# A change to a kernel

A Trainium2 kernel in Tile. Each change is traced through the code before it is run; then its result is given, and at the end why.

## The inputs

From the reference program:

~~~python
D_MODEL = 1024
BATCH = 1
SEQ = 256
DEPTH = 1
DEC_BATCH = 8
DEC_SEQ = 4
PAST_LEN = 1024
PAGE_SIZE = 128
D_PLE = 256
A_GROUPS = 4
A_WIDTH = 128
A_CHUNK = 128
A_DIM = A_GROUPS * A_WIDTH
B_HEADS = 8
B_HEAD_DIM = 64
B_DIM = B_HEADS * B_HEAD_DIM
MOBA_BLOCK = 256
MOBA_TOPK = 3
Q_BLOCK = 64
D_FF = 4 * D_MODEL
IN_DIM = 2 * A_DIM + 3 * B_DIM
EPS = 1e-6
kernel_name = "hymba_gmlp_moba_decode_step"
_drawn_inputs = setup_inputs
def setup_inputs(seed: int = 0) -> dict:
    key = jax.random.key(seed)
    ks = jax.random.split(key, 24)
    n_pages = PAST_LEN // PAGE_SIZE
    n_used = DEC_BATCH * n_pages
    n_pool = n_used + (n_used + 3) // 4
    f32 = jnp.float32
    nrm = lambda k, shp, sc: jax.random.normal(k, shp, f32) * sc
    gain = lambda k, shp: 1.0 + 0.05 * jax.random.normal(k, shp, f32)
    page_table = jax.random.permutation(ks[6], n_pool)[:n_used].reshape(DEC_BATCH, n_pages).astype(jnp.int32)
    return {
        "x_prompt": nrm(ks[0], (BATCH, SEQ, D_MODEL), 1.0),
        "x_sample": nrm(ks[1], (DEC_BATCH, DEC_SEQ, D_MODEL), 1.0),
        "p_prompt": nrm(ks[2], (DEPTH, BATCH, SEQ, D_PLE), 1.0),
        "p_sample": nrm(ks[3], (DEPTH, DEC_BATCH, DEC_SEQ, D_PLE), 1.0),
        "cache_k": nrm(ks[4], (DEPTH, n_pool, PAGE_SIZE, B_HEADS, B_HEAD_DIM), 1.0),
        "cache_v": nrm(ks[5], (DEPTH, n_pool, PAGE_SIZE, B_HEADS, B_HEAD_DIM), 1.0),
        "page_table": page_table,
        "ln1": gain(ks[7], (DEPTH, D_MODEL)),
        "w_in": nrm(ks[8], (DEPTH, D_MODEL, IN_DIM), D_MODEL ** -0.5),
        "a_v_norm": gain(ks[9], (DEPTH, A_GROUPS, A_WIDTH)),
        "a_ws": nrm(ks[10], (DEPTH, A_GROUPS, A_CHUNK, A_CHUNK), A_CHUNK ** -0.5),
        "a_bs": gain(ks[11], (DEPTH, A_GROUPS, A_CHUNK)),
        "q_norm": gain(ks[12], (DEPTH, B_HEAD_DIM)),
        "k_norm": gain(ks[13], (DEPTH, B_HEAD_DIM)),
        "w_out": nrm(ks[14], (DEPTH, A_DIM + B_DIM, D_MODEL), (A_DIM + B_DIM) ** -0.5),
        "ln2": gain(ks[15], (DEPTH, D_MODEL)),
        "w_up": nrm(ks[16], (DEPTH, D_MODEL, D_FF), D_MODEL ** -0.5),
        "w_down": nrm(ks[17], (DEPTH, D_FF, D_MODEL), D_FF ** -0.5),
        "ln3": gain(ks[18], (DEPTH, D_MODEL)),
        "w_ple_gate": nrm(ks[19], (DEPTH, D_MODEL, D_MODEL), D_MODEL ** -0.5),
        "w_ple_proj": nrm(ks[20], (DEPTH, D_PLE, D_MODEL), D_PLE ** -0.5),
        "ple_norm": gain(ks[21], (DEPTH, D_MODEL)),
    }
def setup_inputs(seed=0):
    import zlib
    import numpy as np
    out = dict(_drawn_inputs(seed))
    spreads = {}
    factors = {'a_bs': 2.705, 'q_norm': 8.0, 'ln3': 8.0, 'ple_norm': 3.587}
    for name, (base, spread) in spreads.items():
        noise = np.random.default_rng([zlib.crc32(name.encode()), seed]).standard_normal(out[name].shape)
        drawn = base * np.exp(spread * noise) if base else spread * noise
        out[name] = __import__('jax').numpy.asarray(drawn.astype(out[name].dtype))
    for name, factor in factors.items():
        out[name] = (out[name] * factor).astype(out[name].dtype)
    return out
~~~

## The kernel

This version passes the check below.

~~~python
from contextlib import ExitStack
import concourse.bass as bass
import concourse.tile as tile
from concourse import mybir
from concourse._compat import with_exitstack
F32 = mybir.dt.float32
F32R = mybir.dt.float32r
I32 = mybir.dt.int32
AF = mybir.ActivationFunctionType
OP = mybir.AluOpType
AX = mybir.AxisListType
N = 288
NP = 256
NS = 32
D = 1024
EPS = 1e-6
SCALE = 0.125
NEG = -1e30
NRAW = 4
NHI = 3
NKV = 4
NTMP = 7
NWARM = 10
NPOOL = 80
W_POOL = 32
ORDER = (
    "r w w w l w T w w T w w T w w T w w m w T w w T w T A T S G G T A s G G T w T w A T A w P w T T T T E w w w w E"
).split()
PLE = [4 + i for i, t in enumerate([t for t in ORDER if t in "wE"]) if t == "E"]
@with_exitstack
def tile_decode_step(ctx: ExitStack, tc: tile.TileContext, w, xT, pT, kT, vP, pt, vec, const, aws, abd, abs_,
                     y_o, k_o, vp_o, vs_o, s_o):
    nc = tc.nc
    pe, act, dve, pool, sp = nc.tensor, nc.scalar, nc.vector, nc.gpsimd, nc.sync
    sb = ctx.enter_context(tc.tile_pool(name="sb", bufs=1))
    ps = ctx.enter_context(tc.tile_pool(name="ps", bufs=1, space=bass.MemoryType.PSUM))
    uid = [0]
    def stile(shape, tag, bufs=1, dt=F32):
        uid[0] += 1
        return sb.tile(shape, dt, name=f"{tag}_{uid[0]}", tag=tag, bufs=bufs)
    def ptile(tag, bufs):
        uid[0] += 1
        return ps.tile([128, 512], F32, name=f"{tag}_{uid[0]}", tag=tag, bufs=bufs)
    def mm_ps():
        return ptile("mm", 3)
    def misc_ps():
        return ptile("misc", 3)
    def s_ps():
        return ptile("S", 2)
    def tmp():
        return stile([128, N], "tmp", NTMP)
    pt_sb = stile([1, 64], "pt", dt=I32)
    vec_sb = stile([128, 38], "vec")
    cst = stile([128, 732], "const")
    aws_sb = stile([128, 4, 128], "aws")
    abd_sb = stile([NS, 4, NS], "abd")
    abs_sb = stile([128, 4, 128], "abs")
    ones = stile([128, 128], "ones")
    eps = stile([128, 1], "eps")
    pool.dma_start(pt_sb, pt)
    dve.tensor_scalar(pt_sb, pt_sb, NPOOL - 1, 0, op0=OP.min, op1=OP.max)
    sp.dma_start(vec_sb, vec)
    dve.memset(ones, 1.0)
    dve.memset(eps, EPS)
    first = stile([128, 1], "first")
    act.activation(first, eps, AF.Abs_reciprocal_sqrt)
    heps = stile([128, 1], "heps")
    dve.memset(heps, -0.5 * EPS)
    ln1 = lambda k: vec_sb[:, k:k + 1]
    ln2 = lambda k: vec_sb[:, 8 + k:9 + k]
    ln3 = lambda k: vec_sb[:, 16 + k:17 + k]
    plen = lambda k: vec_sb[:, 24 + k:25 + k]
    avn = lambda k: vec_sb[:, 32 + k:33 + k]
    qng = vec_sb[:, 36:37]
    kng = vec_sb[:, 37:38]
    ident = cst[:, 0:128]
    cmask = cst[:, 128:384]
    blk = cst[:, 384:512]
    omask = cst[:, 512:576]
    hmask = cst[:, 576:584]
    sel = cst[:, 584:600]
    iota = cst[:, 600:604]
    tri = cst[:, 604:732]
    h = stile([128, 8, N], "h")
    early = stile([128, 8 * N], "e")
    Qbd = stile([128, 4 * N], "T6")
    pool.memset(Qbd, 0.0)
    Qb = Qbd[:, :1024].rearrange("p (j b q h) -> p j b q h", j=4, b=8, q=4, h=8)
    NW = w.shape[0]
    raw, hi, lo = {}, {}, {}
    def load_w(c, parts=1):
        raw[c] = stile([128, 1024], "raw", NRAW)
        n = 1024 // parts
        for i in range(parts):
            (pool if 6 <= c < W_POOL else sp).dma_start(raw[c][:, n * i:n * i + n], w[c][:, n * i:n * i + n])
    def split_hi(c, a=0, b=1024):
        if a == 0:
            hi[c] = stile([128, 1024], "hi", NHI, F32R)
        act.activation(hi[c][:, a:b], raw[c][:, a:b], AF.Copy)
    def split_lo(c, a=0, b=1024):
        if a == 0:
            lo[c] = stile([128, 1024], "lo", NHI, F32R)
        dve.tensor_tensor(lo[c][:, a:b], raw[c][:, a:b], hi[c][:, a:b].bitcast(F32), OP.subtract)
    kvt, pages = {}, {}
    def load_page(t, i):
        if i == 0:
            kvt[t] = stile([128, 4096], "kv", NKV)
        g, kind, n = t // 8, (t // 4) % 2, t % 4
        idx = (4 * g + i // 2) * 8 + 2 * n + i % 2
        if idx // 4 not in pages:
            pages[idx // 4] = nc.values_load_multi_w_load_instructions(
                pt_sb[0:1, idx // 4 * 4:idx // 4 * 4 + 4], (sp.engine,), min_val=0, max_val=NPOOL - 1,
                skip_runtime_bounds_check_because="the table is clamped to the pool on the chip")[1]
        src = (vP if kind else kT)[bass.ds(pages[idx // 4][idx % 4], 1)].rearrange("o p f -> p (o f)")
        sp.dma_start(kvt[t][:, 512 * i:512 * (i + 1)], src)
    cur = {"w": 4, "page": 0, "used": 0, "split": 4, "wn": 0, "pe": 0.0}
    def pump():
        while cur["w"] < min(cur["split"] + NRAW, NW):
            load_w(cur["w"])
            cur["w"] += 1
        while cur["page"] < min(8 * (cur["used"] + NKV), 128):
            load_page(*divmod(cur["page"], 8))
            cur["page"] += 1
    pending = []
    def resume(gen):
        r = next(gen, None)
        if r is None:
            return
        if isinstance(r, tuple):
            pending.append([0, 1, cur["pe"] + r[0], gen])
        else:
            pending.append([r, 0 if r else 2, 0.0, gen])
    def due(phase):
        while True:
            q = next((q for q in pending if q[0] == 0 and q[1] == phase and q[2] <= cur["pe"]), None)
            if q is None:
                return
            pending.remove(q)
            resume(q[3])
            if phase == 1:
                due(2)
    def step(unit=None, weights=None):
        if weights is not None:
            cur["wn"] = weights
            while cur["split"] <= weights:
                split_hi(cur["split"])
                split_lo(cur["split"])
                cur["split"] += 1
        ahead = [c for c in range(cur["split"], cur["wn"] + 3) if c in raw]
        for c in ahead:
            split_hi(c)
        for q in pending:
            q[0] = max(q[0] - 1, 0)
        due(0)
        due(1)
        if unit is not None:
            resume(unit)
        for c in ahead:
            split_lo(c)
            cur["split"] = c + 1
        pump()
        due(2)
    def lacks(*names):
        return any(done.get(k, 0) < n for k, n in names)
    def need(*names):
        while lacks(*names):
            assert pending, names
            for q in list(pending):
                if q in pending:
                    pending.remove(q)
                    resume(q[3])
    def drain():
        while pending:
            for q in pending:
                q[2] = 0.0
            step()
    done = {}
    def finish(name):
        done[name] = done.get(name, 0) + 1
    def mm(out, lhsT, rhs, us, **kw):
        pe.matmul(out, lhsT=lhsT, rhs=rhs, **kw)
        cur["pe"] += us
    def tr(out, src, us=0.11):
        pe.transpose(out, src, ident)
        cur["pe"] += us
    def mm3(out, wh, wl, xh, xl, start, stop):
        cur["pe"] += 0.4
        pe.matmul(out, lhsT=wh, rhs=xh, start=start, stop=False)
        pe.matmul(out, lhsT=wh, rhs=xl, start=False, stop=False)
        pe.matmul(out, lhsT=wl, rhs=xh, start=False, stop=stop)
    def split(dh, dl, src, scale=None):
        if scale is None:
            act.activation(dh, src, AF.Copy)
            dve.tensor_tensor(dl, src, dh.bitcast(F32), OP.subtract)
        else:
            act.activation(dh, src, AF.Copy, scale=scale)
            dve.scalar_tensor_tensor(dl, src, scale, dh.bitcast(F32), OP.mult, OP.subtract)
    def stat(src, lhsT):
        p = misc_ps()
        mm(p[:, :N], lhsT, src, 0.49, start=True, stop=True)
        return p[:, :N]
    def rsqrt_act(ss, count):
        y, v, y2 = tmp(), tmp(), tmp()
        act.activation(y, ss, AF.Abs_reciprocal_sqrt, bias=eps, scale=1.0 / count)
        act.activation(v, ss, AF.Identity, bias=heps, scale=-0.5 / count)
        act.activation(y2, y, AF.Square)
        return y, v, y2
    def rsqrt_dve(r, y, v, y2):
        dve.tensor_tensor(v, v, y2, OP.mult)
        dve.scalar_tensor_tensor(r, v, 1.5, y, OP.add, OP.mult)
    def g_rstd(name, acc):
        t = rsqrt_act(stat(acc, ones), D)
        yield 0
        st[name] = stile([128, N], "rs", 2)
        rsqrt_dve(st[name], *t)
    st = {}
    def k8(c, A, B, p=None):
        p = mm_ps() if p is None else p
        for k in range(8):
            s = slice(128 * k, 128 * k + 128)
            mm3(p[:, :N], hi[c][:, s], lo[c][:, s], A[:, k], B[:, k], k == 0, k == 7)
        return p[:, :N]
    def load_x(eng, a, b):
        eng.dma_start(h[:, a:b], xT[:, a:b])
    load_x(act, 0, 1)
    load_w(0, 2)
    load_x(act, 1, 2)
    load_x(act, 2, 4)
    load_x(act, 4, 6)
    load_w(1, 2)
    load_w(2, 2)
    load_w(3, 2)
    load_x(sp, 6, 8)
    sp.dma_start(cst, const)
    Ah = stile([128, 8, N], "Ah", dt=F32R)
    Al = stile([128, 8, N], "Al", dt=F32R)
    sqx = [stile([128, 4, N], "T2"), stile([128, 4, N], "T3")]
    xacc = tmp()
    warm = misc_ps()
    for _ in range(NWARM):
        pe.matmul(warm[:, 0:128], lhsT=ones, rhs=ones, start=True, stop=True)
    qp = [s_ps(), s_ps(), mm_ps(), mm_ps()]
    for c in range(4):
        for i in range(2):
            k = 2 * c + i
            split(Ah[:, k], Al[:, k], h[:, k], ln1(k))
            split_hi(c, 512 * i, 512 * i + 512)
            split_lo(c, 512 * i, 512 * i + 512)
            for j in range(4):
                s = slice(512 * i + 128 * j, 512 * i + 128 * j + 128)
                mm3(qp[j][:, :N], hi[c][:, s], lo[c][:, s], Ah[:, k], Al[:, k], k == 0, k == 7)
        if c % 2:
            act.activation(sqx[c // 2], h[:, 2 * c - 2:2 * c + 2], AF.Square)
    pump()
    dve.tensor_tensor(sqx[0], sqx[0], sqx[1], OP.add)
    dve.tensor_tensor(sqx[0][:, 0:2], sqx[0][:, 0:2], sqx[0][:, 2:4], OP.add)
    dve.tensor_tensor(xacc, sqx[0][:, 0], sqx[0][:, 1], OP.add)
    def load_p():
        t = stile([128, 4 * N], "T5")
        p_sb = t[:, :2 * N].rearrange("p (k n) -> p k n", k=2)
        act.dma_start(p_sb, pT)
        t = stile([128, 4 * N], "T6").bitcast(F32R)
        st["p"] = [t[:, 2 * N * i:2 * N * i + 2 * N].rearrange("p (k n) -> p k n", k=2) for i in range(2)]
        split(*st["p"], p_sb)
    def u_ple(c, i):
        ph, pl = st["p"]
        ps = []
        for j in range(4):
            p = mm_ps() if j % 2 else misc_ps()
            ps.append(p)
            for k in range(2):
                s = slice(512 * k + 128 * j, 512 * k + 128 * j + 128)
                mm3(p[:, :N], hi[c][:, s], lo[c][:, s], ph[:, k], pl[:, k], k == 0, k == 1)
            if j % 2:
                if j == 3:
                    yield 1
                else:
                    due(1)
                if "e" not in st:
                    st["e"] = stile([128, 8, N], "e")
                e = st["e"]
                for jj in (j - 1, j):
                    act.activation(e[:, 4 * i + jj], ps[jj][:, :N], AF.Copy)
    def g_embed():
        acc = stile([128, N], "acc", 1)
        e = st["e"]
        act.activation(acc, e[:, 0], AF.Square)
        for m in range(1, 8):
            yield 1
            q = tmp()
            act.activation(q, e[:, m], AF.Square)
            dve.tensor_tensor(acc, acc, q, OP.add)
        yield (3.0,)
        t = rsqrt_act(stat(acc, ones), D)
        yield 0
        r = stile([128, N], "rs", 2)
        rsqrt_dve(r, *t)
        for m in range(8):
            yield 1
            dve.scalar_tensor_tensor(e[:, m], e[:, m], plen(m), r, OP.mult, OP.mult)
    def in_tile(c, name, tag):
        j = c % 4
        finish("in")
        if j == 0:
            st[name] = stile([128, 4, N], tag)
        return j, st[name][:, j]
    def u_qk(c, name, tag, g):
        p = qp[c][:, :N] if c < 4 else k8(c, Ah, Al, misc_ps() if c == 5 else None)
        yield 1
        j, dst = in_tile(c, name, tag)
        dve.tensor_tensor(dst, p, st["r1"], OP.mult)
        sq = tmp()
        act.activation(sq, dst, AF.Square)
        yield (3.3 if c < 2 else 6.4 if c < 4 else 6,)
        t = rsqrt_act(stat(sq, blk), 64)
        yield 0
        r = tmp()
        rsqrt_dve(r, *t)
        dve.scalar_tensor_tensor(dst, dst, g, r, OP.mult, OP.mult)
        finish(name)
        if name == "q":
            for hh in range(2):
                pp = slice(64 * hh, 64 * hh + 64)
                src = dst[pp, NP:N].rearrange("p (b q) -> p b q", b=8)
                if hh:
                    act.activation(Qb[pp, j, :, :, 2 * j + hh], src, AF.Copy)
                else:
                    dve.tensor_copy(Qb[pp, j, :, :, 2 * j + hh], src)
    def nat(src, dst_p, dst_s):
        p = misc_ps()
        for c in range(2):
            tr(p[:, 128 * c:128 * c + 128], src[:, 128 * c:128 * c + 128])
        tr(p[0:NS, 256:384], src[:, NP:N])
        act.activation(dst_p, p[:, 0:256].rearrange("p (c f) -> p c f", c=2), AF.Copy)
        act.activation(dst_s, p[0:NS, 256:384], AF.Copy)
    vn_p = stile([128, 2, 512], "vnp")
    vn_s = stile([NS, 512], "vns")
    def u_v(c):
        p = k8(c, Ah, Al)
        yield 1
        j, dst = in_tile(c, "v", "T4")
        dve.tensor_tensor(dst, p, st["r1"], OP.mult)
        yield (2.0,)
        f = slice(128 * j, 128 * j + 128)
        nat(dst, vn_p[:, :, f], vn_s[:, f])
        finish("v")
    def u_a(c):
        p = k8(c, Ah, Al)
        yield 1
        j, dst = in_tile(c, "a", "T1")
        dve.tensor_tensor(dst, p, st["r1"], OP.mult)
        act.activation(dst, dst, AF.Gelu_apprx_tanh)
        sq = early[:, 384 * j:384 * j + N]
        act.activation(sq, dst, AF.Square)
        st[f"sq{j}"] = sq
        if j < 3:
            return
        for i in range(2):
            yield (2.5,)
            ts = [rsqrt_act(stat(st[f"sq{j}"], ones), 128) for j in (2 * i, 2 * i + 1)]
            yield 0
            for j in (2 * i, 2 * i + 1):
                r = tmp()
                rsqrt_dve(r, *ts[j % 2])
                dst = st["a"][:, j]
                dve.scalar_tensor_tensor(dst, dst, avn(j), r, OP.mult, OP.mult)
        for j in range(4):
            if j % 2 == 0:
                yield (3.0,)
            t = early[:, 384 * j:384 * j + 384]
            st[f"an{j}"] = t
            nat(st["a"][:, j], t[:, :256].rearrange("p (c f) -> p c f", c=2), t[0:NS, 256:384])
            finish("a")
    def u_u(c):
        p = k8(c, Ah, Al)
        yield 1
        j, dst = in_tile(c, "u", "T5")
        dve.tensor_tensor(dst, p, st["r1"], OP.mult)
        act.activation(dst, dst, AF.Gelu_apprx_tanh)
        finish("u")
    def mix():
        if "m" not in st:
            st["m"] = (stile([128, 8, N], "Ah", dt=F32R), stile([128, 8, N], "Al", dt=F32R))
        return st["m"]
    def u_g(g):
        need(("u", 4), ("a", 4))
        an = st[f"an{g}"]
        p = misc_ps()
        cur["pe"] += 1.0
        for c in range(2):
            pe.matmul(p[:, 128 * c:128 * c + 128], lhsT=an[:, 128 * c:128 * c + 128], rhs=aws_sb[:, g, :],
                      start=True, stop=True)
        pe.matmul(p[:, NP:N], lhsT=an[0:NS, 256:384], rhs=abd_sb[:, g, :], start=True, stop=True)
        yield 1
        Mh, Ml = mix()
        t = tmp()
        dve.tensor_tensor(t[:, :NP].rearrange("p (c t) -> p c t", c=2), p[:, :NP].rearrange("p (c t) -> p c t", c=2),
                          abs_sb[:, g:g + 1, :].to_broadcast([128, 2, 128]), OP.add)
        dve.tensor_tensor(t[:, NP:].rearrange("p (b t) -> p b t", b=8), p[:, NP:N].rearrange("p (b t) -> p b t", b=8),
                          abs_sb[:, g:g + 1, 0:4].to_broadcast([128, 8, 4]), OP.add)
        dve.tensor_tensor(t, t, st["u"][:, g], OP.mult)
        act.activation(Mh[:, g], t, AF.Copy)
        yield 0
        dve.tensor_tensor(Ml[:, g], t, Mh[:, g].bitcast(F32), OP.subtract)
        finish("g")
    def u_A(j):
        qn, kn = st["q"], st["k"]
        need(("q", 4), ("k", 4))
        S = [misc_ps(), misc_ps()]
        for q0, c0, n in ((0, 0, 128), (128, 256, 256)):
            for hh in range(2):
                pp = slice(64 * hh, 64 * hh + 64)
                mm(S[hh][:, c0:c0 + n], qn[pp, j, q0:q0 + 128], kn[pp, j, 0:n], 0.21, start=True, stop=True,
                   tile_position=(64 * hh, 0))
        yield 1
        mx = stile([128, 4], "pmx", 2)
        sm = stile([128, 4], "psm", 2)
        if j % 2:
            P = [early[:, 1536:1920], early[:, 1920:2304]]
        else:
            P = [stile([128, 384], "PP", 2) for _ in range(2)]
        for hh in range(2):
            for i, (a, b) in enumerate(((0, 128), (256, 512))):
                dve.tensor_tensor_reduce(P[hh][:, 128 * i:128 * i + b - a], S[hh][:, a:b], cmask[:, 256 - b + a:], 1.0,
                                         -3e38, OP.add, OP.max, mx[:, 2 * hh + i:2 * hh + i + 1])
        dve.tensor_scalar(mx, mx, -SCALE, None, op0=OP.mult)
        for hh in range(2):
            for i, (a, b) in enumerate(((0, 128), (128, 384))):
                act.activation(P[hh][:, a:b], P[hh][:, a:b], AF.Exp, bias=mx[:, 2 * hh + i:2 * hh + i + 1], scale=SCALE,
                               accum_out=sm[:, 2 * hh + i:2 * hh + i + 1])
        yield 0
        dve.reciprocal(sm, sm)
        for hh in range(2):
            for i, (a, b) in enumerate(((0, 128), (128, 384))):
                dve.tensor_scalar(P[hh][:, a:b], P[hh][:, a:b], sm[:, 2 * hh + i:2 * hh + i + 1], None, op0=OP.mult)
        yield (6.0,)
        PT = [stile([128, 384], "PPT", 4) for _ in range(2)]
        for hh in range(2):
            p = misc_ps()
            for c in range(3):
                tr(p[:, 128 * c:128 * c + 128], P[hh][:, 128 * c:128 * c + 128])
            if hh:
                dve.tensor_copy(PT[hh], p[:, 0:384])
            else:
                act.activation(PT[hh], p[:, 0:384], AF.Copy)
        yield (2.0,)
        while lacks(("v", 4), ("in", 20)):
            yield (1.0,)
        Mh, Ml = mix()
        p = misc_ps()
        for kt, n in ((0, 256), (1, 128)):
            for hh in range(2):
                f = slice(128 * j + 64 * hh, 128 * j + 64 * hh + 64)
                mm(p[64 * hh:64 * hh + 64, 256 - n:256], vn_p[:, kt, f], PT[hh][:, 256 * kt:256 * kt + n], 0.21,
                   start=kt == 0, stop=kt == 1, tile_position=(0, 64 * hh))
        yield 1
        split(Mh[:, 4 + j, :NP], Ml[:, 4 + j, :NP], p[:, 0:256])
        finish("A")
    def u_K(t):
        need(("q", 4))
        g, n = t // 8, t % 4
        kt = kvt[t].rearrange("p (b j c s) -> p b j c s", b=4, j=2, c=4)
        if n % 2 == 0:
            st[f"S{n // 2}"] = s_ps()
        S = st[f"S{n // 2}"]
        c0 = 256 * (n % 2)
        for j in range(4):
            for b in range(4):
                q0 = 256 * j + 128 * g + 32 * b
                pe.matmul(S[32 * b:32 * b + 32, c0:c0 + 256].rearrange("p (j s) -> p j s", j=2),
                          lhsT=Qbd[:, q0:q0 + 32], rhs=kt[:, b, :, j, :],
                          start=j == 0, stop=j == 3, tile_position=(0, 32 * b))
        cur["pe"] += 1.9
        if n == 3:
            need(("k", 4))
            po = misc_ps()
            for j in range(4):
                pe.matmul(po[:, 0:NS], lhsT=Qbd[:, 256 * j + 128 * g:256 * j + 128 * g + 128],
                          rhs=st["k"][:, j, NP:N], start=j == 0, stop=j == 3)
        cur["used"] += 1
        yield 1
        if n == 0:
            st["bs"] = stile([128, 4], "bs", 2)
            st["bm"] = stile([128, 5], "bm", 2)
            st["ow"] = stile([128, NS], "ow", 2)
        bs, bm, ow = st["bs"], st["bm"], st["ow"]
        dve.tensor_reduce(bs[:, n:n + 1], S[:, c0:c0 + 256], AX.X, OP.add)
        dve.tensor_reduce(bm[:, n:n + 1], S[:, c0:c0 + 256], AX.X, OP.max)
        if n < 3:
            return
        S0, S1 = st["S0"], st["S1"]
        dve.tensor_tensor(ow, po[:, 0:NS], omask[:, 32 * g:32 * g + 32], OP.add)
        dve.tensor_reduce(bm[:, 4:5], ow, AX.X, OP.max)
        P = stile([128, 4 * N], "T4" if g else "T5")
        s1 = stile([128, 8], "s1", 2)
        w4 = stile([128, 4], "w4", 2)
        b5 = stile([128, 5], "b5", 2)
        dve.tensor_reduce(s1[:, 0:1], bs, AX.X, OP.min)
        dve.scalar_tensor_tensor(w4, bs, s1[:, 0:1], iota, OP.is_le, OP.mult)
        dve.tensor_reduce(s1[:, 1:2], w4, AX.X, OP.max)
        dve.tensor_scalar(b5[:, 0:4], w4, s1[:, 1:2], NEG, op0=OP.is_equal, op1=OP.mult)
        dve.memset(b5[:, 4:5], 0.0)
        dve.tensor_tensor(bm, bm, b5, OP.add)
        dve.tensor_reduce(s1[:, 2:3], bm, AX.X, OP.max)
        dve.tensor_scalar(b5, b5, s1[:, 2:3], SCALE, op0=OP.subtract, op1=OP.mult)
        sm = stile([128, 5], "sm", 2)
        for n in range(4):
            act.activation(P[:, 256 * n:256 * n + 256], (S0, S1)[n // 2][:, 256 * (n % 2):256 * (n % 2) + 256],
                           AF.Exp, bias=b5[:, n:n + 1], scale=SCALE, accum_out=sm[:, n:n + 1])
        act.activation(P[:, 1024:1056], ow, AF.Exp, bias=b5[:, 4:5], scale=SCALE, accum_out=sm[:, 4:5])
        yield 0
        rs = stile([128, 1], "rsum", 2)
        dve.tensor_reduce(rs, sm, AX.X, OP.add)
        dve.reciprocal(rs, rs)
        st[f"rs{g}"] = rs
        yield (2.5,)
        PT = stile([128, 4 * N], "PT")
        for i in range(2):
            p = misc_ps()
            for c in range(4):
                tr(p[:, 128 * c:128 * c + 128], P[:, 512 * i + 128 * c:512 * i + 128 * c + 128])
            if i:
                dve.tensor_copy(PT[:, 512 * i:512 * i + 512], p)
            else:
                act.activation(PT[:, 512 * i:512 * i + 512], p, AF.Copy)
        p = misc_ps()
        tr(p[0:NS, 0:128], P[:, 1024:1056])
        dve.tensor_copy(PT[0:NS, 1024:1152], p[0:NS, 0:128])
        st[f"PT{g}"] = PT
        finish(f"PT{g}")
    def u_V(t):
        g, n = t // 8, t % 4
        need((f"PT{g}", 1), ("v", 4))
        cur["pe"] += 1.9
        PT, vt = st[f"PT{g}"], kvt[t]
        if n == 0:
            st["O"] = s_ps()
            for b in range(4):
                pe.matmul(st["O"][32 * b:32 * b + 32, :], lhsT=PT[0:NS, 1024 + 32 * b:1056 + 32 * b], rhs=vn_s,
                          start=True, stop=False, tile_position=(0, 32 * b))
        O = st["O"]
        for j in range(2):
            for b in range(4):
                c = 128 * (2 * n + j) + 32 * b
                v0 = 512 * (2 * b + j)
                pe.matmul(O[32 * b:32 * b + 32, :], lhsT=PT[:, c:c + 32], rhs=vt[:, v0:v0 + 512],
                          start=False, stop=n == 3 and j == 1, tile_position=(0, 32 * b))
        cur["used"] += 1
        if n < 3:
            return
        yield 1
        Om = stile([128, 4 * N], "T4")[:, :512]
        dve.scalar_tensor_tensor(Om.rearrange("p (h d) -> p h d", h=8), O.rearrange("p (h d) -> p h d", h=8),
                                 st[f"rs{g}"], hmask[:, :, None].to_broadcast([128, 8, 64]), OP.mult, OP.mult)
        yield (1.6,)
        Mh, Ml = mix()
        p = misc_ps()
        cur["pe"] += 0.9
        for j in range(4):
            pe.matmul(p[:, 16 * j:16 * j + 16], lhsT=Om[:, 128 * j:128 * j + 128], rhs=sel, start=True, stop=True)
        yield 1
        tk = slice(NP + 16 * g, NP + 16 * g + 16)
        split(Mh[:, 4:8, tk], Ml[:, 4:8, tk], p[:, 0:64].rearrange("p (j t) -> p j t", j=4))
        finish("O")
    def u_out(c, half, i):
        need(("g", 4), *((("A", 4), ("O", 2)) if half else ()))
        Mh, Ml = mix()
        P = []
        for jj in range(2):
            p = mm_ps()
            P.append(p)
            for k in range(4):
                s = slice(256 * k + 128 * jj, 256 * k + 128 * jj + 128)
                mm3(p[:, :N], hi[c][:, s], lo[c][:, s], Mh[:, 4 * half + k], Ml[:, 4 * half + k], k == 0, k == 3)
        yield 1
        for jj in range(2):
            m = 2 * i + jj
            dve.tensor_tensor(h[:, m], h[:, m], P[jj][:, :N], OP.add)
            if half:
                if jj == 0:
                    st[f"L{i}"] = stile([128, 4 * N], f"T{i + 1}")
                t = st[f"L{i}"].bitcast(F32R).rearrange("p (k s n) -> p k s n", k=2, s=2)
                residual(m, t[:, jj, 0], t[:, jj, 1], ln2(m))
    def residual(m, dh, dl, g):
        split(dh, dl, h[:, m], g)
        if m == 0:
            st["acc"] = stile([128, N], "acc", 1)
            act.activation(st["acc"], h[:, m], AF.Square)
        else:
            q = tmp()
            act.activation(q, h[:, m], AF.Square)
            dve.tensor_tensor(st["acc"], st["acc"], q, OP.add)
    def mask_aws():
        dve.tensor_tensor(aws_sb, aws_sb, tri[:, None, :].to_broadcast([128, 4, 128]), OP.mult)
        dve.tensor_tensor(abd_sb, abd_sb, tri[0:NS, None, 0:NS].to_broadcast([NS, 4, NS]), OP.mult)
    in_units = (
        lambda c: u_qk(c, "q", "T2", qng), lambda c: u_qk(c, "k", "T3", kng), u_v, u_a, u_u,
    )
    def u_w(c):
        if c in PLE:
            return u_ple(c, PLE.index(c))
        n = c - sum(p < c for p in PLE)
        if n < 20:
            return in_units[n // 4](n)
        return u_out(c, *divmod(n - 20, 4))
    wn, kn, cnt = 4, 0, {"G": 0, "A": 0}
    for op in ORDER:
        if op in "wE":
            step(u_w(wn), wn)
            wn += 1
        elif op == "T":
            step((u_V if (kn // 4) % 2 else u_K)(kn))
            kn += 1
        elif op in "GA":
            step((u_g if op == "G" else u_A)(cnt[op]))
            cnt[op] += 1
        elif op == "-":
            step()
        elif op == "r":
            for _ in g_rstd("r1", xacc):
                pass
            for c in range(4):
                resume(u_w(c))
        elif op == "l":
            for o, t in ((aws_sb, aws), (abd_sb, abd), (abs_sb, abs_.partition_broadcast(128))):
                tc.keep_in_program_order(act.dma_start(o, t))
        elif op == "m":
            mask_aws()
        elif op == "P":
            load_p()
        elif op == "s":
            tc.keep_in_program_order(sp.dma_start(s_o, st["a"][:, :, NP:N]))
        elif op == "S":
            for o, t in ((k_o, st["k"]), (vp_o, vn_p), (vs_o, vn_s)):
                tc.keep_in_program_order(sp.dma_start(o, t))
    hid = []
    for s in range(4):
        t = stile([128, 4096], "kv", NKV)
        hid += [t[:, 2 * N * i:2 * N * i + 2 * N] for i in range(7)]
    for nm in ("T5", "T6"):
        t = stile([128, 4 * N], nm)
        hid += [t[:, 2 * N * i:2 * N * i + 2 * N] for i in range(2)]
    hid = [t.bitcast(F32R).rearrange("p (s n) -> p s n", s=2) for t in hid]
    class Parts:
        def __init__(self, s):
            self.s = s
        def __getitem__(self, ix):
            k = ix[1]
            return st[f"L{k // 2}"].bitcast(F32R).rearrange("p (k s n) -> p k s n", k=2, s=2)[:, k % 2, self.s]
    def u_up(c, m):
        if m == 1:
            yield from ()
        p = k8(c, Parts(0), Parts(1))
        yield 2 if m == 0 else 1
        t, r = tmp(), tmp()
        dve.tensor_tensor(t, p, st["r2"], OP.mult)
        dve.scalar_tensor_tensor(r, t, 0.0, t, OP.max, OP.mult)
        act.activation(hid[m][:, 0], r, AF.Copy)
        yield 0
        dve.tensor_tensor(hid[m][:, 1], r, hid[m][:, 0].bitcast(F32), OP.subtract)
    def rstd_at(us, name):
        yield (us,)
        yield from g_rstd(name, st["acc"])
    def u_dn(c, m, kg):
        if kg == 0:
            st["dp"] = mm_ps()
        p = st["dp"]
        for k in range(8):
            s = slice(128 * k, 128 * k + 128)
            x = hid[8 * kg + k]
            mm3(p[:, :N], hi[c][:, s], lo[c][:, s], x[:, 0], x[:, 1], kg == 0 and k == 0, kg == 3 and k == 7)
        if kg < 3:
            return
        yield 1
        dve.tensor_tensor(h[:, m], h[:, m], p[:, :N], OP.add)
        residual(m, Gh[:, m], Gl[:, m], ln3(m))
    def u_gate(c, m):
        p = k8(c, Gh, Gl)
        yield 2 if m == 0 else 1
        t = tmp()
        for n in (slice(0, N),) if m < 7 else (slice(0, N // 2), slice(N // 2, N)):
            dve.tensor_tensor(t[:, n], p[:, n], st["r3"][:, n], OP.mult)
            act.activation(t[:, n], t[:, n], AF.Sigmoid)
        for n in (slice(0, N),) if m < 7 else (slice(0, N // 2), slice(N // 2, N)):
            dve.tensor_tensor(t[:, n], t[:, n], st["e"][:, m, n], OP.mult)
            dve.tensor_tensor(h[:, m, n], t[:, n], h[:, m, n], OP.add)
            sp.dma_start(y_o[:, m, n], h[:, m, n])
    for m in range(32):
        if m == 1:
            resume(rstd_at(0.0, "r2"))
        if m == 4:
            resume(g_embed())
        step(u_up(wn, m), wn)
        wn += 1
    Gh = stile([128, 8, N], "Ah", dt=F32R)
    Gl = stile([128, 8, N], "Al", dt=F32R)
    for m in range(8):
        for kg in range(4):
            step(u_dn(wn, m, kg), wn)
            wn += 1
    for m in range(8):
        if m == 1:
            resume(rstd_at(0.0, "r3"))
        step(u_gate(wn, m), wn)
        wn += 1
    drain()
    in_order(tc, mybir.EngineType.PE)
    in_order(tc, mybir.EngineType.SP)
def in_order(tc, engine):
    found = [i for i in tc.nc.cur_bb.bb.instructions if i.engine == engine]
    for a, b in zip(found, found[1:]):
        tc.add_manual_dep(b, a.name, mybir.DependencyInfo(mybir.DependencyClass.NoSync, mybir.DependencyReason.DATA),
                          reason="in_order")
def _constants():
    import numpy as np
    c = np.zeros((128, 732), np.float32)
    i = np.arange(128)
    c[:, 0:128] = np.eye(128)
    c[:, 256:384] = np.where(i[None, :] <= i[:, None], 0.0, NEG)
    c[:, 384:512] = (i[:, None] // 64 == i[None, :] // 64)
    b4, q = i // 32, (i % 32) // 8
    for g in range(2):
        key = np.arange(32)
        ok = (key[None, :] // 4 == (4 * g + b4)[:, None]) & (key[None, :] % 4 <= q[:, None])
        c[:, 512 + 32 * g:544 + 32 * g] = np.where(ok, 0.0, NEG)
    c[:, 576:584] = (i[:, None] % 8 == np.arange(8)[None, :])
    c[:, 584:600] = (i[:, None] // 8 == np.arange(16)[None, :])
    c[:, 600:604] = np.arange(1, 5)[None, :]
    c[:, 604:732] = (i[None, :] >= i[:, None])
    return c
def kernel(x_prompt, x_sample, p_prompt, p_sample, cache_k, cache_v, page_table,
           ln1, w_in, a_v_norm, a_ws, a_bs, q_norm, k_norm, w_out,
           ln2, w_up, w_down, ln3, w_ple_gate, w_ple_proj, ple_norm):
    import numpy as np
    import concourse.bacc as _bacc
    from concourse.bass_utils import run_bass_kernel_spmd as _run
    A = lambda a: np.asarray(a)
    x = np.concatenate([A(x_prompt).reshape(NP, D), A(x_sample).reshape(NS, D)])
    p = np.concatenate([A(p_prompt).reshape(NP, 256), A(p_sample).reshape(NS, 256)])
    feat = lambda a: a.T.reshape(-1, 128, N).transpose(1, 0, 2)
    def chunks(m, kt, nf):
        a = A(m)
        a = a.reshape(a.shape[0] // (128 * kt), kt, 128, a.shape[1] // nf, nf)
        return a.transpose(3, 0, 2, 1, 4).reshape(-1, 128, 1024)
    wi = A(w_in)[0]
    cols = [wi[:, s:s + 512] for s in (1024, 1536, 2048, 512, 0)]
    wo = A(w_out)[0]
    head = np.concatenate([chunks(cols[0], 2, 512)] + [chunks(c, 8, 128) for c in cols[1:]] + [chunks(wo[:512], 4, 256), chunks(wo[512:], 4, 256)])
    ple = chunks(A(w_ple_proj)[0], 2, 512)
    for i, c in enumerate(PLE):
        head = np.concatenate([head[:c], ple[i:i + 1], head[c:]])
    wall = np.concatenate(
        [head, chunks(A(w_up)[0], 8, 128), chunks(A(w_down)[0], 8, 128), chunks(A(w_ple_gate)[0], 8, 128)])
    kc = A(cache_k)[0].reshape(NPOOL, 128, 4, 2, 64).transpose(0, 3, 4, 2, 1).reshape(NPOOL, 128, 512)
    vc = A(cache_v)[0].reshape(NPOOL, 128, 512)
    c8 = lambda a: A(a).reshape(-1, 128).T
    vec = np.concatenate([c8(ln1), c8(ln2), c8(ln3), c8(ple_norm), A(a_v_norm)[0].T,
                          np.tile(A(q_norm)[0], 2)[:, None], np.tile(A(k_norm)[0], 2)[:, None]], axis=1)
    ws = A(a_ws)[0]
    aws = ws.transpose(2, 0, 1)
    abd = np.zeros((8, 4, 4, 8, 4), np.float32)
    for b in range(8):
        abd[b, :, :, b, :] = ws[:, :4, :4].transpose(2, 0, 1)
    ins = {
        "w": wall, "xT": feat(x), "pT": feat(p), "kT": kc, "vP": vc,
        "pt": A(page_table).reshape(1, 64), "vec": vec, "const": _constants(),
        "aws": aws, "abd": abd.reshape(NS, 4, NS), "abs": A(a_bs)[0],
    }
    ins = {k: np.ascontiguousarray(v) for k, v in ins.items()}
    outs = {"y_o": (128, 8, N), "k_o": (128, 4, N), "vp_o": (128, 2, 512), "vs_o": (NS, 512), "s_o": (128, 4, NS)}
    nc = _bacc.Bacc("TRN2", target_bir_lowering=False, num_devices=1)
    args = [nc.dram_tensor(k, v.shape, mybir.dt.from_np(v.dtype), kind="ExternalInput").ap() for k, v in ins.items()]
    args += [nc.dram_tensor(k, s, F32, kind="ExternalOutput").ap() for k, s in outs.items()]
    with tile.TileContext(nc) as tc:
        tile_decode_step(tc, *args)
    r = _run(nc, [ins], core_ids=[0]).results[0]
    tok = lambda a: np.ascontiguousarray(np.asarray(a).transpose(2, 1, 0).reshape(a.shape[2], -1))
    y, k, s = (tok(r[n]) for n in ("y_o", "k_o", "s_o"))
    vp = np.ascontiguousarray(np.asarray(r["vp_o"]).transpose(1, 0, 2))
    return (y[:NP].reshape(1, NP, D), y[NP:].reshape(8, 4, D),
            k[:NP].reshape(1, 1, NP, 8, 64), vp.reshape(1, 1, NP, 8, 64),
            k[NP:].reshape(1, 8, 4, 8, 64), np.asarray(r["vs_o"]).reshape(1, 8, 4, 8, 64),
            s.reshape(1, 8, 4, 4, 128))
~~~

## The check

Each version is built for the chip and then run in the instruction-level simulator with its race detector on. The run must end, and the outputs must be finite and agree with the reference within bounds. A version can fail by a data race, a semaphore race, a deadlock, NaN or inf, wrong values, a read of memory that it has not written, or a refusal by the build. The simulator fills memory that was never written with NaN and refuses most reads of bytes that still belong to an earlier tile. Tile gives a tile its slot at its first write; tiles of one tag take their slots in the order in which the code first writes them, while other ready work may be reordered; a deadlock over slots is found when the kernel is built.

## Change 1, to the kernel above

~~~diff
--- before.py
+++ after.py
@@ -20,15 +20,16 @@
 NHI = 3
 NKV = 4
 NTMP = 7
-NWARM = 10
+NWARM = 8
+NV = 38
 NPOOL = 80
 W_POOL = 32
 ORDER = (
-    "r w w w l w T w w T w w T w w T w w m w T w w T w T A T S G G T A s G G T w T w A T A w P w T T T T E w w w w E"
+    "r w w w l w T w w T w w T w T w T w w m w T w w T w T A G T A G G T G s A A w T T P w T T w w T T S E w w w w E"
 ).split()
 PLE = [4 + i for i, t in enumerate([t for t in ORDER if t in "wE"]) if t == "E"]
 @with_exitstack
-def tile_decode_step(ctx: ExitStack, tc: tile.TileContext, w, xT, pT, kT, vP, pt, vec, const, aws, abd, abs_,
+def tile_decode_step(ctx: ExitStack, tc: tile.TileContext, w, xT, pT, kT, vP, pt, const, aws, abd, abs_,
                      y_o, k_o, vp_o, vs_o, s_o):
     nc = tc.nc
     pe, act, dve, pool, sp = nc.tensor, nc.scalar, nc.vector, nc.gpsimd, nc.sync
@@ -50,20 +51,18 @@
     def tmp():
         return stile([128, N], "tmp", NTMP)
     pt_sb = stile([1, 64], "pt", dt=I32)
-    vec_sb = stile([128, 38], "vec")
     cst = stile([128, 732], "const")
     aws_sb = stile([128, 4, 128], "aws")
     abd_sb = stile([NS, 4, NS], "abd")
     abs_sb = stile([128, 4, 128], "abs")
+    gx = stile([128, NV + 8 * N], "h")
+    vec_sb = gx[:, :NV]
+    h = gx[:, NV:].rearrange("p (k n) -> p k n", k=8)
     ones = stile([128, 128], "ones")
     eps = stile([128, 1], "eps")
     pool.dma_start(pt_sb, pt)
-    dve.tensor_scalar(pt_sb, pt_sb, NPOOL - 1, 0, op0=OP.min, op1=OP.max)
-    sp.dma_start(vec_sb, vec)
     dve.memset(ones, 1.0)
     dve.memset(eps, EPS)
-    first = stile([128, 1], "first")
-    act.activation(first, eps, AF.Abs_reciprocal_sqrt)
     heps = stile([128, 1], "heps")
     dve.memset(heps, -0.5 * EPS)
     ln1 = lambda k: vec_sb[:, k:k + 1]
@@ -81,7 +80,6 @@
     sel = cst[:, 584:600]
     iota = cst[:, 600:604]
     tri = cst[:, 604:732]
-    h = stile([128, 8, N], "h")
     early = stile([128, 8 * N], "e")
     Qbd = stile([128, 4 * N], "T6")
     pool.memset(Qbd, 0.0)
@@ -105,13 +103,13 @@
     def load_page(t, i):
         if i == 0:
             kvt[t] = stile([128, 4096], "kv", NKV)
-        g, kind, n = t // 8, (t // 4) % 2, t % 4
+        kind, g, n = t // 8, (t // 4) % 2, t % 4
         idx = (4 * g + i // 2) * 8 + 2 * n + i % 2
-        if idx // 4 not in pages:
-            pages[idx // 4] = nc.values_load_multi_w_load_instructions(
+        if (kind, idx // 4) not in pages:
+            pages[kind, idx // 4] = nc.values_load_multi_w_load_instructions(
                 pt_sb[0:1, idx // 4 * 4:idx // 4 * 4 + 4], (sp.engine,), min_val=0, max_val=NPOOL - 1,
                 skip_runtime_bounds_check_because="the table is clamped to the pool on the chip")[1]
-        src = (vP if kind else kT)[bass.ds(pages[idx // 4][idx % 4], 1)].rearrange("o p f -> p (o f)")
+        src = (vP if kind else kT)[bass.ds(pages[kind, idx // 4][idx % 4], 1)].rearrange("o p f -> p (o f)")
         sp.dma_start(kvt[t][:, 512 * i:512 * (i + 1)], src)
     cur = {"w": 4, "page": 0, "used": 0, "split": 4, "wn": 0, "pe": 0.0}
     def pump():
@@ -221,20 +219,20 @@
             mm3(p[:, :N], hi[c][:, s], lo[c][:, s], A[:, k], B[:, k], k == 0, k == 7)
         return p[:, :N]
     def load_x(eng, a, b):
-        eng.dma_start(h[:, a:b], xT[:, a:b])
-    load_x(act, 0, 1)
+        eng.dma_start(gx[:, NV + N * a:NV + N * b], xT[:, NV + N * a:NV + N * b])
     load_w(0, 2)
+    act.dma_start(gx[:, 0:NV + N], xT[:, 0:NV + N])
     load_x(act, 1, 2)
-    load_x(act, 2, 4)
-    load_x(act, 4, 6)
-    load_w(1, 2)
-    load_w(2, 2)
-    load_w(3, 2)
-    load_x(sp, 6, 8)
+    first = stile([128, 1], "first")
+    act.activation(first, eps, AF.Abs_reciprocal_sqrt)
+    for c in range(1, 4):
+        load_x(sp, 2 * c, 2 * c + 2)
+        load_w(c, 2)
     sp.dma_start(cst, const)
     Ah = stile([128, 8, N], "Ah", dt=F32R)
     Al = stile([128, 8, N], "Al", dt=F32R)
-    sqx = [stile([128, 4, N], "T2"), stile([128, 4, N], "T3")]
+    sqx = [stile([128, 4, N], f"T{2 + i}") for i in range(2)]
+    sq2 = lambda c: sqx[c // 2][:, 2 * (c % 2):2 * (c % 2) + 2]
     xacc = tmp()
     warm = misc_ps()
     for _ in range(NWARM):
@@ -244,16 +242,19 @@
         for i in range(2):
             k = 2 * c + i
             split(Ah[:, k], Al[:, k], h[:, k], ln1(k))
-            split_hi(c, 512 * i, 512 * i + 512)
-            split_lo(c, 512 * i, 512 * i + 512)
+            for a in (0, 256) if k == 0 else (0,):
+                b = a + (256 if k == 0 else 512)
+                split_hi(c, 512 * i + a, 512 * i + b)
+                split_lo(c, 512 * i + a, 512 * i + b)
             for j in range(4):
                 s = slice(512 * i + 128 * j, 512 * i + 128 * j + 128)
                 mm3(qp[j][:, :N], hi[c][:, s], lo[c][:, s], Ah[:, k], Al[:, k], k == 0, k == 7)
-        if c % 2:
-            act.activation(sqx[c // 2], h[:, 2 * c - 2:2 * c + 2], AF.Square)
+        act.activation(sq2(c), h[:, 2 * c:2 * c + 2], AF.Square)
+        if c == 0:
+            dve.tensor_scalar(pt_sb, pt_sb, NPOOL - 1, 0, op0=OP.min, op1=OP.max)
+        else:
+            dve.tensor_tensor(sq2(0), sq2(0), sq2(c), OP.add)
     pump()
-    dve.tensor_tensor(sqx[0], sqx[0], sqx[1], OP.add)
-    dve.tensor_tensor(sqx[0][:, 0:2], sqx[0][:, 0:2], sqx[0][:, 2:4], OP.add)
     dve.tensor_tensor(xacc, sqx[0][:, 0], sqx[0][:, 1], OP.add)
     def load_p():
         t = stile([128, 4 * N], "T5")
@@ -458,7 +459,7 @@
         finish("A")
     def u_K(t):
         need(("q", 4))
-        g, n = t // 8, t % 4
+        g, n = t // 4, t % 4
         kt = kvt[t].rearrange("p (b j c s) -> p b j c s", b=4, j=2, c=4)
         if n % 2 == 0:
             st[f"S{n // 2}"] = s_ps()
@@ -514,6 +515,8 @@
         dve.reciprocal(rs, rs)
         st[f"rs{g}"] = rs
         yield (2.5,)
+        while g and lacks(("V0", 1)):
+            yield (0.5,)
         PT = stile([128, 4 * N], "PT")
         for i in range(2):
             p = misc_ps()
@@ -529,7 +532,7 @@
         st[f"PT{g}"] = PT
         finish(f"PT{g}")
     def u_V(t):
-        g, n = t // 8, t % 4
+        g, n = t // 4 - 2, t % 4
         need((f"PT{g}", 1), ("v", 4))
         cur["pe"] += 1.9
         PT, vt = st[f"PT{g}"], kvt[t]
@@ -548,8 +551,9 @@
         cur["used"] += 1
         if n < 3:
             return
-        yield 1
-        Om = stile([128, 4 * N], "T4")[:, :512]
+        finish(f"V{g}")
+        yield 1
+        Om = stile([128, 4 * N], "T4")[:, :512] if g else early[:, 0:512]
         dve.scalar_tensor_tensor(Om.rearrange("p (h d) -> p h d", h=8), O.rearrange("p (h d) -> p h d", h=8),
                                  st[f"rs{g}"], hmask[:, :, None].to_broadcast([128, 8, 64]), OP.mult, OP.mult)
         yield (1.6,)
@@ -609,7 +613,7 @@
             step(u_w(wn), wn)
             wn += 1
         elif op == "T":
-            step((u_V if (kn // 4) % 2 else u_K)(kn))
+            step((u_V if kn >= 8 else u_K)(kn))
             kn += 1
         elif op in "GA":
             step((u_g if op == "G" else u_A)(cnt[op]))
@@ -762,8 +766,8 @@
     for b in range(8):
         abd[b, :, :, b, :] = ws[:, :4, :4].transpose(2, 0, 1)
     ins = {
-        "w": wall, "xT": feat(x), "pT": feat(p), "kT": kc, "vP": vc,
-        "pt": A(page_table).reshape(1, 64), "vec": vec, "const": _constants(),
+        "w": wall, "xT": np.concatenate([vec, feat(x).reshape(128, -1)], axis=1), "pT": feat(p), "kT": kc, "vP": vc,
+        "pt": A(page_table).reshape(1, 64), "const": _constants(),
         "aws": aws, "abd": abd.reshape(NS, 4, NS), "abs": A(a_bs)[0],
     }
     ins = {k: np.ascontiguousarray(v) for k, v in ins.items()}
~~~

### Trace

1. Hunks in order.
 - NWARM 10→8, `NV = 38`, new ORDER.
 - `vec` leaves the arguments. Tile `gx` [128, 2342] under tag "h" holds vec and h as views.
 - The clamp of `pt_sb` and the `first` activation move.
 - `load_page`: `kind, g` are swapped, and `pages` is keyed by (kind, group).
 - Input DMAs are regrouped over ACT and SP.
 - Squares go per chunk into `sq2(c)` (tags T2, T3). The first half of chunk 0 is split in 256-column pieces.
 - `u_K`/`u_V` change g. PT1 waits for "V0". Om of g=0 moves from T4 to `early[:, 0:512]`.
 - The dispatch is `kn >= 8`. The host concatenates vec and x.

2. ORDER counts. The w/E tokens after the initial four chunks are w4..w23, E24, w25..w28, E29. So n=0..19 are input units, 20..23 are `u_out` half 0, and w25..w28 half 1. There are sixteen T, four A and four G. `head` is spliced by the same PLE = [24, 29]. T0..T7 are K and T8..T15 are V. For t=8, `load_page` gives kind 1, g 0, and `u_V` gives 8//4-2=0; for t=15 both give g 1; for t=5 both sides give kind 0, g 1. Consistent.

3. gx. DMA `gx[:, 0:NV+N]` covers vec and x chunk 0; `load_x` covers chunk 1 on ACT, then 2-3, 4-5, 6-7 on SP. Columns 0..2341 are all written before `h[:, k]` is read. The host width is 38+2304=2342, matching. vec's 152 bytes move into gx, so space hardly changes.

4. Start loop. With k=0 the pieces are (0,256),(256,512); `if a == 0` creates hi/lo once. For i=1, a is 512, with no new tile. `sq2`: c=0 → sqx[0][0:2], c=1 → sqx[0][2:4], c=2 → sqx[1][0:2], c=3 → sqx[1][2:4]; each is added into sq2(0), and xacc sums its two columns. All eight squares are counted once.

5. Is `pt_sb` read before the clamp? Pages load only in `pump()`, first called after the loop; the clamp is traced at c=0. Registers: groups are now reloaded for V, and group (4g+i//2)*2+n//2 serves two tiles, so lifetimes are shorter than when K's values stayed for V.

6. Slots of kv and S. `load_page` for tile t needs used ≥ t-3, so the matmuls of t-4 are already traced. S tiles go qp0, qp1, S0/S1 of g0, S0/S1 of g1, O0, O1. T3's softmax is resumed in step w13, before T4 rebinds `st["S0"]`. T7's is resumed in step A0, before T8 takes O0. No slot depends on a later-traced reader.

7. T5: P0 is written at w13 and transposed by w15 (target 2.5 after w13; T4 1.9 + w14 3.2). u first writes T5 in step T5, after that. u is last read after G3, in step A2; `load_p` comes later. T4: v, then P1 in step A0, then Om1 after T15. T6: Qbd is last read at T7, before P. These close.

8. PT has one buffer. K1 loops on `lacks(("V0", 1))`, yielding 0.5 each time, so `due(1)` does not spin. V0 finishes in unit T11 after its last matmul is traced. In step w21 K1 goes on and writes PT1, whose slot PT0 can yield. T12 needs PT1, done. T8 needs PT0, produced at w15.

9. Om0 in `early[:, 0:512]` overlaps an0 and an1. Their readers are G0 and G1; Om0 is written in step w21. The matmul reading Om0 follows at T12, before E24 first writes the new "e" tile. The order is safe, provided a and u finish before G0. Taking pe at w16 as 0: the first a stats run at T5 (3.2 ≥ 2.5), the second at w18 (9.28 ≥ 6.68), nat 0-1 at T6 (13.46 ≥ 13.26), nat 2-3 at T7 (19.22 ≥ 17.12). u's last tile ends in step T7. G0's `need` forces nothing.

10. A1 and A3 share `early[:, 1536:2304]`, and they now stand close. Is A1's P transposed before A3 overwrites it? `step` runs `due(0)` before `due(1)`, so A3's write is traced first in w20. Set pe=0 after G0. A0's target is 6.0. K1's target is -1+2.5=1.5. T8 → 1.9; in step A1, K1 resumes (target 2.4); A1 → 2.74. In step G1, `due(0)` writes A1's P, giving it phase 2.

11. A plain reading would put A1's normalise after G1, target 9.74, reached only at w20 and too late. But in G1 `due(1)` resumes K1 (2.4 ≤ 2.74), and `if phase == 1: due(2)` then runs A1's normalise at pe 2.74, so its target is 8.74. Onward: G1 3.74, G2 4.74, T9 6.64; G3 starts with A0's transposes (+0.66 → 7.30), unit → 8.30; A2 → 9.14. Step A3 starts at 9.14 ≥ 8.74, so A1's transposes are traced there. A3's P is written in step w20. The order holds, by 0.4.

12. PP for A2 is written in step A3; A0's transposes read the old pair at G3. PPT has four buffers: A0's PV is traced in step A3 (9.80 ≥ 9.30 after A1's transposes), A1's PV by T10, A3's transposes (target about 17.5) near w21. All free in time, and before E24.

13. misc has three banks: G holds one and A two, each only until the next step's `due(0)`, which precedes PE work. At E24 the held tiles are one ple bank and the transient Om bank. No cycle appears. Two engines sharing a bank are ordered by Tile's dependencies, as these are ordinary tiles.

14. Outputs. `s` follows G3, after a is normalised. `S` follows T15; k (T3), vn_p and vn_s are intact, since `L2` takes T3 only in half 1. These DMAs are traced before reuse.

15. The Trainium skill's DVE page warns of two SBUF inputs starting in different quadrants; gx's views start at partition 0, like their partners.

16. Weighing: the riskiest access is A3's write of `early[:, 1536:2304]` against A1's read, closed by `if phase == 1: due(2)`, which sets A1's target to 8.74. Next is PT1, closed by `lacks(("V0", 1))`. No fault stands; the forecast is that it passes.

Verdict before the run: it passes the check (chance of passing: 85 in 100).

### Result

The version passed the check. It also gave the right result on a Trainium2 chip.

## Why change 1 passed

A near version deadlocked:

~~~text
DeadlockException: Deadlock detected!
Tile PPT_217_1457 (needed by I-1463, InstActivation from kernel.py::446) is waiting for a slot of tag 'PPT' of pool 'sb' (bufs=4); all of that tag's slots are held by PPT_188_1226, PPT_189_1227, PPT_203_1323, PPT_204_1324.
Tile T5_313_2095 (needed by I-2096, InstDMACopy from kernel.py::262) is waiting for a slot of tag 'T5' of pool 'sb' (bufs=1); all of that tag's slots are held by T5_235_1524.
Tile misc_252_1592 (needed by I-1593, InstMatmult from kernel.py::182) is waiting for a slot of tag 'misc' of pool 'ps' (bufs=3); all of that tag's slots are held by misc_219_1459, misc_220_1464, misc_251_1587.
[cut]
~~~

From that version to this one:

~~~diff
--- before.py
+++ after.py
@@ -26,5 +26,5 @@
 W_POOL = 32
 ORDER = (
-    "r w w w l w T w w T w w T w A T w A T w A T w m A T w w S T w w T G G T G G s T w T w T w P T w T T E w w w w E"
+    "r w w w l w T w w T w w T w T w T w w m w T w w T w T A G T A G G T G s A A w T T P w T T w w T T S E w w w w E"
 ).split()
 PLE = [4 + i for i, t in enumerate([t for t in ORDER if t in "wE"]) if t == "E"]
~~~

The easiest place to break is tag "PPT": `PT = [stile([128, 384], "PPT", 4) for _ in range(2)]` gives two slots to each `u_A`, so A0 and A1 fill all four. A pair is freed only by its PV matmuls, which sit behind `while lacks(("v", 4), ("in", 20))`, and `in_order` keeps PE in traced order.

The passing ORDER has sixteen w before the first A. With the four initial units, `in` reaches 20 in step T7, before A0. The gate is then open, and only the `cur["pe"]` targets decide: A0's PV is traced in step A3, ahead of A2's transposes.

The near ORDER starts A0 after nine w and A3 after twelve, so the gate stays shut while A2 is transposed. The message shows it: `PPT_217_1457` waits on slots held by `PPT_188_1226`, `PPT_189_1227`, `PPT_203_1323` and `PPT_204_1324`, two pairs, likely A0 and A1. `misc_219_1459` and `misc_220_1464` are likely A2's transposes that cannot be copied out, so PE stalls at `misc_252_1592` and never reaches the PV that would free PPT. The T5 wait is likely a consequence.

The deciding rule, slots held until their readers run while PE keeps program order, comes from the code and the message. The near version was stopped at build, so nothing of it reached a chip.

The trace in hindsight. No step's conclusion proves false here, but one detail of step 9 does: by the same counts the matmul that reads Om0 is traced in step w21, not at T12. Step w21 starts at 20.64, so the target is 22.24, and A2's PV (0.84), A3's PV (0.84) and K1's nine transposes (0.99) take the count to 23.31 within that step's `due(1)`. It still comes after the write of Om0 and before E24, so the order is safe. Step 12 is the one that decided the case: "A0's PV is traced in step A3 (9.80 ≥ 9.30 after A1's transposes)". The recount agrees: 9.14 + 0.66 = 9.80, and the target is 7.30 + 2.0 = 9.30. It leaves out the gate `lacks(("v", 4), ("in", 20))`, so it shows that PPT is freed without naming what opens the way. Step 11's margin also recounts, 9.14 against 8.74. Step 16 ranks `early[:, 1536:2304]` and PT1 above PPT, where the near version broke. The result settles the doubts over PT1, the `early` overlap and the misc banks for this ORDER, and the chip run gave the right result too.

To carry over. When an issue order is rearranged, check for each unit that holds slots of a shared tag whether the gate before its freeing reader opens before enough later units claim that tag, given that PE runs in traced order.
